# A change to a kernel

A Trainium2 kernel in raw Bass. Each change is traced through the code before it is run; then its result is given, and at the end why.

## The inputs

From the reference program:

~~~python
D_MODEL = 1024
BATCH = 1
SEQ = 256
DEPTH = 1
GRID_W = 64
CTX_LEN = 256
D_MIX = D_MODEL
HEAD_DIM = 64
RW_W = D_MIX // 4
RW_H = RW_W // HEAD_DIM
RW_DH = HEAD_DIM
RW_LW = 64
RW_LA = 64
RW_LG = 128
NA_W = D_MIX // 2
NA_H = NA_W // HEAD_DIM
NA_KR = 8
NA_KC = 16
SC_W = D_MIX - RW_W - NA_W
SC_K = 3
PEER_H = 8
PEER_NKEYS = 128
PEER_N = PEER_NKEYS * PEER_NKEYS
PEER_DQ = 256
PEER_TOPK = 16
PEER_CHUNK = 128
NORM_EPS = 1e-6
GN_EPS = 64e-5
NEG_INF = -1e30
IN_SPLITS = (RW_W, RW_W, RW_W, 2 * RW_LW, 2 * RW_LA, RW_LG, NA_W, NA_W, NA_W, SC_W, SC_W, SC_W)
D_IN = sum(IN_SPLITS)
DEPTH_2 = 4
N_MIXERS = 3
Q_BLK = 128
EPS = 1e-6
NEG = -1e30
FORCE = 1e4
NSA_HEADS = 16
NSA_DK = 64
NSA_KV = 4
NSA_REP = NSA_HEADS // NSA_KV
CMP_LEN = 32
CMP_STRIDE = 16
CMP_HID = 256
SEL_LEN = 64
SEL_TOPK = 16
WIN = 512
NSA_QW = NSA_HEADS * NSA_DK
NSA_KVW = NSA_KV * NSA_DK
NSA_IN = NSA_QW + 6 * NSA_KVW + 3 * NSA_HEADS
SB_HEADS = 16
SB_DH = D_MODEL // SB_HEADS
DIFF_HEADS = 8
D_FF = 2816
def setup_inputs(seed=0):
    out = dict(first_inputs(seed))
    for name, value in second_inputs(seed + 1).items():
        if name != "x":
            out[name + "_2"] = value
    return out
def setup_inputs(seed=0):
    import zlib
    import numpy as np
    out = dict(_drawn_inputs(seed))
    spreads = {}
    factors = {'norm1_g': 5.956,
     'norm2_g': 62.832,
     'rw_w_up': 61.401,
     'rw_a0': 64.0,
     'rw_k_k': 200.0,
     'rw_k_a': 64.0,
     'rw_lnx_g': 200.0,
     'na_rpb': 64.0,
     'diff_subln_g_2': 46.849,
     'rw_w0': 7.281,
     'rw_a_up': 3.614}
    for name, (base, spread) in spreads.items():
        noise = np.random.default_rng([zlib.crc32(name.encode()), seed]).standard_normal(out[name].shape)
        drawn = base * np.exp(spread * noise) if base else spread * noise
        out[name] = jnp.asarray(drawn.astype(out[name].dtype))
    for name, factor in factors.items():
        out[name] = (out[name] * factor).astype(out[name].dtype)
    return out
~~~

## The kernel

This version passes the check below. Parts that the changes do not touch are left out, as marked.

~~~python
from contextlib import ExitStack, contextmanager
import numpy as np
import concourse.bass as bass
from concourse import mybir
F32 = mybir.dt.float32
F32R = mybir.dt.float32r
U32 = mybir.dt.uint32
ALU = mybir.AluOpType
ACT = mybir.ActivationFunctionType
AX = mybir.AxisListType
P = 128
D = 1024
KD = D // P
T = 256
TT = T // P
# ... lines 16 to 22 left out
BANK = 512
# ... lines 24 to 35 left out
REST_COLS, LAYER_COLS = 4 * KD, 9 * KD
# ... lines 37 to 50 left out
        self.sem = sem
        self.base = 0
    def at(self, n):
        return self.base + n
# ... lines 55 to 58 left out
        self.sem = sem
# ... lines 60 to 78 left out
class Core:
# ... lines 80 to 90 left out
        self.w_used = ctx.enter_context(nc.semaphore("w_used"))
        self.a_loaded = [ctx.enter_context(nc.semaphore(f"a_loaded{s}")) for s in range(A_SLOTS)]
        self.a_used = ctx.enter_context(nc.semaphore("a_used"))
        self.hi_made = ctx.enter_context(nc.semaphore("w_hi_made"))
        self.lo_made = ctx.enter_context(nc.semaphore("w_lo_made"))
        self.w_issued = self.w_taken = 0
        self.split_from = self.split_issued = 0
        self.a_issued = self.a_taken = 0
    def semaphore_of(self, name):
        if name not in self.signals:
            self.signals[name] = self.retired.pop() if self.retired else Signal(
                self.ctx.enter_context(self.nc.semaphore(name)))
        return self.signals[name]
    def retire(self, **counts):
        for name, n in counts.items():
            signal = self.signals.pop(name)
            signal.passed(n)
            self.retired.append(signal)
# ... lines 109 to 114 stand in the diff
        pe.wait_ge(self.w_loaded[n % W_SLOTS], (turn + (n // W_SLOTS + 1)) * 16)
    def issue_w(self, sp, take):
        total = self.w_stream.shape[0]
        upto = min(self.w_taken + take + W_SLOTS, total)
        n = self.w_issued
        if n < W_SLOTS:
            for n in range(0, W_SLOTS):
                sp.dma_start(self.ring[:, n, :], self.w_stream[n]).then_inc(self.w_loaded[n], 16)
            n = W_SLOTS
        turns = (upto - n) // W_SLOTS
        if turns > 1:
            with sp.Fori(0, turns, 1) as i:
                for s in range(W_SLOTS):
                    sp.wait_ge(self.w_used, i * W_SLOTS + (n + s - W_SLOTS + 1))
                    src = self.w_stream[bass.ds(i * W_SLOTS + (n + s), 1), :, :]
                    sp.dma_start(self.ring[:, (n + s) % W_SLOTS, :],
                                 src.rearrange("a p n -> p (a n)")).then_inc(
                                     self.w_loaded[(n + s) % W_SLOTS], 16)
# ... lines 133 to 175 left out
    def ring_dots(self, dve, n, cond_row, cols, each):
        for b in each:
# ... lines 178 to 180 left out
            last = dve.tensor_tensor_reduce(rows, rows, cond_row, 1.0, 0.0, ALU.mult, ALU.add, cols[:, b:b + 1])
            if b == 1:
                last.then_inc(self.w_used, 1)
    def load_w(self, sp, n, turn=0):
        sp.wait_ge(self.w_used, turn * W_SLOTS + (n - W_SLOTS + 1))
        src = self.w_stream[bass.ds(turn * W_SLOTS + n, 1), :, :]
        sp.dma_start(self.ring[:, n % W_SLOTS, :], src.rearrange("a p n -> p (a n)")).then_inc(
            self.w_loaded[n % W_SLOTS], 16)
    def load_a(self, sp, n, turn=0):
        sp.wait_ge(self.a_used, turn * A_SLOTS + (n - A_SLOTS + 1))
        src = self.a_stream[bass.ds(turn * A_SLOTS + (n - A_BASE), 1), :, :]
        sp.dma_start(self.a_ring[:, n % A_SLOTS, :], src.rearrange("a p n -> p (a n)")).then_inc(
            self.a_loaded[n % A_SLOTS], 16)
    def mod_dots(self, dve, n, cond_row, cols):
        dve.wait_ge(self.a_loaded[n % A_SLOTS], (n // A_SLOTS + 1) * 16)
        for b in range(2):
            rows = self.a_ring[:, n % A_SLOTS, b * D:(b + 1) * D]
            last = dve.tensor_tensor_reduce(rows, rows, cond_row, 1.0, 0.0, ALU.mult, ALU.add, cols[:, b:b + 1])
# ... lines 199 to 201 left out
        return eng.activation(out, in_, ACT.Copy, scale=scale)
# ... lines 203 to 207 left out
def wide(ap, n):
    return bass.AP(ap.tensor, ap.offset, [list(x) for x in ap.ap] + [[0, n]])
def shape_columns(core, dve, layer, cols, subs):
    for s in subs:
        dve.tensor_copy(core.shift[:, s, :], cols[:, s, 0, :])
        last = dve.scalar_tensor_tensor(out=core.gain[:, s, :], in0=cols[:, s, 1, :], scalar=1.0,
# ... lines 214 to 218 left out
class Tail:
    def __init__(self, core, ctx, post, pre, order, room=None):
        self.core, self.post, self.pre, self.order = core, post, pre, order
# ... lines 222 to 237 left out
    def post_square(self, act, t, half, n):
        core = self.core
        act.wait_ge(self.y_ready.sem, self.y_ready.at(2 * t + half + 1))
        square = self.ss[:, 0, t, half:half + 1]
        act.activation(self.junk[:, half * BANK:(half + 1) * BANK], core.y[:, 2 * t + half, :], ACT.Square,
# ... lines 243 to 251 left out
        core = self.core
# ... lines 253 to 260 left out
        core = self.core
# ... lines 262 to 272 left out
    def scalar(self, act):
        core = self.core
        act.preload_act_table_set("sqrt_and_others")
        seen = [0] * TT
        for i, (t, half) in enumerate(self.order if self.n_post else ()):
            act.wait_ge(self.y_ready.sem, self.y_ready.at(i + 1))
            square = self.ss[:, 0, t, half:half + 1]
            act.activation(self.junk[:, half * BANK:(half + 1) * BANK], core.y[:, 2 * t + half, :], ACT.Square,
# ... lines 281 to 295 left out
        core = self.core
# ... lines 297 to 304 left out
        core = self.core
# ... lines 306 to 309 left out
    def vector(self, dve):
        core = self.core
# ... lines 312 to 314 left out
        for i, (t, half) in enumerate(self.order if self.n_post else ()):
            part = slice(half * BANK, (half + 1) * BANK)
# ... lines 317 to 329 left out
    def scale_rows(self, dve, t, n):
        core = self.core
# ... lines 332 to 335 left out
        for half in range(2):
            part = slice(half * BANK, (half + 1) * BANK)
            dve.tensor_scalar(self.xn[:, t, part], core.x[:, t, part], self.rate[:, 1, t:t + 1], None,
                              ALU.mult).then_inc(self.xn_made.sem, 1)
    def gated(self, dve, t, half, n):
        core = self.core
        part = slice(half * BANK, (half + 1) * BANK)
# ... lines 343 to 347 left out
        core = self.core
# ... lines 349 to 363 left out
        core, done = self.core, self.core.dve_steps.done
# ... lines 365 to 370 left out
    def warm(self, pe, n):
        core = self.core
        row = core.ones_r[:, 0:1]
        for _ in range(n):
            pe.matmul(core.y[:, 0, :], core.ones_r[:], bass.AP(row.tensor, row.offset, [list(row.ap[0]), [0, BANK]]),
                      start=True, stop=True)
    def tensor(self, pe, warm=WARM):
        core = self.core
# ... lines 379 to 438 left out
    core.split_issued = splits.stop
    tail.passed()
FF_TURNS = (FF_STEPS - 3) // 2
MOD_SHARES = ((28, KD), (20, 2 * KD))
def ffn_stage(core, mod_part, post, pre):
# ... lines 444 to 448 left out
    layer, part = mod_part or (0, 0)
    n_mod = MOD_ITEMS // 2 if mod_part is not None else 0
    n_cols, n_gates = MOD_SHARES[part]
    cols = slice(MOD_SHARES[0][0] * part, MOD_SHARES[0][0] * part + n_cols)
    gate_chunks = slice(KD * part, KD * part + n_gates)
# ... lines 454 to 465 left out
    with ExitStack() as ctx:
# ... lines 467 to 481 left out
        def _(sp):
# ... lines 483 to 491 left out
            for m in range(core.w_issued, w_to):
# ... lines 493 to 497 left out
                elif off == 0 and 0 <= pair < (n_mod - A_SLOTS) // 2:
# ... lines 499 to 515 left out
        def _(pe):
# ... lines 517 to 528 left out
            def down_half(s, t, half):
                halves = [w.rearrange("p (m k) n -> p m (k n)", m=2) for w in core.w_halves(down_item(s))]
                for m in range(2):
                    last = in_three(pe, core.y[:, 2 * t + half, :],
                                    [h[:, s % 2, m, t * P:(t + 1) * P] for h in hid],
                                    [w[:, m, half * BANK:(half + 1) * BANK] for w in halves],
# ... lines 535 to 607 left out
        def _(dve):
# ... lines 609 to 618 left out
            def mods(s):
                if s == 0:
                    dve.wait_ge(cond_made.sem, cond_made.at(1))
                for c in (4 * s, 4 * s + 2):
                    dst = core.mod_cols[:, cols][:, c:c + 2] if c < n_cols else gate_cols[:, c - n_cols:c - n_cols + 2]
                    core.mod_dots(dve, a0 + c // 2, cond_row[:], dst)
            def finish_mods():
# ... lines 626 to 630 left out
                done(dve, dve.tensor_tensor(core.mod_cols[:, cols], core.mod_cols[:, cols], bias[:, 0:n_cols], ALU.add))
# ... lines 632 to 657 left out
    core.split_issued = splits.stop
def projections(core, items, units, side=None, split=True, ahead=S_AHEAD, tables=(), led=0, consts=(), beside=None):
# ... lines 660 to 733 left out
    core.split_issued = splits.stop if split else core.split_issued
# ... lines 735 to 737 left out
def across(core, src, item, out, scale=1.0):
    def half(m):
        return (P, lambda w, h, k: w[:, k, m * P:(m + 1) * P], lambda w, h, k: h[:, k, :])
    return (item, [half(0), half(1)], src,
            lambda eng, is_act, bank: put(eng, is_act, out, bank.rearrange("p (m n) -> p m n", m=2), scale))
def along(core, src, item, out, cols=WN):
    def half(t):
        return (P, lambda w, h, k: h[:, k, t * P:(t + 1) * P], lambda w, h, k: w[:, k, :])
    return (item, [half(0), half(1)], src,
            lambda eng, is_act, bank: put(eng, is_act, out,
                                          bank.rearrange("p (t n) -> p t n", t=TT)[:, :, 0:cols]))
def across_twice(core, src, item, out):
    item, halves, _, _ = across(core, src, item, None)
    def copies(eng, is_act, bank):
        pairs = bank.rearrange("p (m n) -> p m n", m=2)
# ... lines 753 to 762 left out
def out_projection(core, src, ahead=S_AHEAD, post=None, pre=None, room=None):
# ... lines 764 to 821 left out
    core.split_issued = splits.stop
LOGITS = 2 * BANK
L_BUFS = 3
HALVES = (slice(0, DH), slice(DH, 2 * DH))
SCORES_AHEAD = 2
def attention(core, ctx, mixer, split=True):
# ... lines 828 to 835 left out
    n_pairs, ways = mixer.pairs, mixer.value_ways
    with ExitStack() as inner:
        L = core.sb(inner, "logits", [P, L_BUFS, mixer.width])
        pT = core.sb(inner, "probs_T", [P, 2, mixer.turned_width])
# ... lines 840 to 846 left out
        def _(pe):
            def score(p):
                if p >= mixer.score_bufs:
                    pe.wait_ge(logits.sem, logits.at(p - mixer.score_bufs + 1))
                for last in mixer.score(pe, p):
                    last.then_inc(scored.sem, 1)
            def turn(p):
                if mixer.weighs:
                    pe.wait_ge(weighed.sem, weighed.at(p + 1))
                else:
                    pe.wait_ge(raised.sem, raised.at(p + 1))
                if p >= mixer.turn_bufs:
                    pe.wait_ge(copied.sem, copied.at(p - mixer.turn_bufs + 1))
                if mixer.turns_in_out and p >= 2:
                    pe.wait_ge(out.sem, out.at(p - 1))
                mixer.turn(pe, p, L[:, p % L_BUFS, :]).then_inc(turned.sem, 1)
            def value(p):
                pe.wait_ge(copied.sem, copied.at(p + 1))
                if p >= 2:
                    pe.wait_ge(out.sem, out.at(p - 1))
                for last in mixer.value(pe, p, pT[:, p % 2, :]):
# ... lines 868 to 879 stand in the diff
            for n in splits:
                core.split_lo(pool, n)
            mixer.beside(pool)
        @block.scalar
        def _(act):
            for n in splits:
                core.split_hi(act, n)
            if not mixer.primes:
                act.preload_act_table_set("exp_and_others")
            mixer.prepare_act(act)
            def prime(p):
                act.wait_ge(scored.sem, scored.at(2 * (p + 1)))
                if p >= 2:
                    act.wait_ge(logits.sem, logits.at(p - 1))
                mixer.prime(act, p).then_inc(primed.sem, 1)
            def exps(p):
                act.wait_ge(logits.sem, logits.at(p + 1))
                b = p % L_BUFS
                mixer.exps(act, p, L[:, b, :], mx[:, b, :], sums[:, b, :]).then_inc(raised.sem, 1)
            def copy(p):
# ... lines 900 to 902 left out
                mixer.copies(act, p, pT[:, p % 2, :]).then_inc(copied.sem, 1)
            def copy_out(p):
                act.wait_ge(valued.sem, valued.at(ways * (p + 1)))
                mixer.out(act, p).then_inc(out.sem, 1)
            if mixer.primes:
                act.preload_act_table_set("natural_log_exp_and_others")
                prime(0)
            for p in range(n_pairs + 2):
                if mixer.primes and p + 1 < n_pairs:
                    prime(p + 1)
                if p < n_pairs:
                    exps(p)
                if 1 <= p <= n_pairs:
# ... lines 916 to 919 left out
        def _(dve):
            def logit(p):
# ... lines 922 to 924 left out
                if mixer.primes:
                    dve.wait_ge(primed.sem, primed.at(p + 1))
                b = p % L_BUFS
                mixer.logits(dve, p, L[:, b, :], mx[:, b, :]).then_inc(logits.sem, 1)
            def weigh(p):
                dve.wait_ge(raised.sem, raised.at(p + 1))
                b = p % L_BUFS
                mixer.weigh(dve, p, L[:, b, :], sums[:, b, :]).then_inc(weighed.sem, 1)
            mixer.prepare(dve, L)
            if mixer.tables and not mixer.masked_scores:
                dve.wait_ge(tables.sem, tables.at(16 * mixer.tables))
            logit(0)
            for p in range(n_pairs):
                if p + 1 < n_pairs:
                    logit(p + 1)
                if mixer.weighs:
                    weigh(p)
    core.split_issued = splits.stop if split else core.split_issued
    scored.passed(2 * n_pairs)
    valued.passed(ways * n_pairs)
    for s in (logits, raised, turned, copied, out):
        s.passed(n_pairs)
    if mixer.weighs:
        weighed.passed(n_pairs)
    if mixer.primes:
        primed.passed(n_pairs)
    tables.passed(16 * mixer.tables)
def causal(t):
    return (t + 1) * P
def alibi(core, h, t):
    return core.alibi[:, h, T - causal(t):T]
class Pairs:
# ... lines 957 to 962 stand in the diff
    turn_bufs = 2
    value_ways = 2
    def at(self, p):
        pair, t = p // TT, p % TT
        return pair, t, slice(t * P, (t + 1) * P), causal(t)
    def bank(self, p, half):
        return self.core.ps[:, 2 * (p % self.score_bufs) + half, :]
    def out_bank(self, p):
        return self.core.ps[:, 6 + p % 2, 0:P]
    def prepare(self, dve, L):
        pass
    def prepare_act(self, act):
        pass
    def beside(self, pool):
        pass
    def finish_maxima(self, dve, mx, last):
        self.core.dve_steps.done(dve, last)
        return dve.tensor_scalar(mx, mx, -1.0, None, ALU.mult)
# ... lines 981 to 986 stand in the diff
    cmp_at = 4 * T
    width = 4 * T + DH
    turned_width = 2 * BANK + P
    def __init__(self, core, ctx):
        self.core = core
        self.qT = core.sb(ctx, "qT", [P, KD, T])
        self.ksT = core.sb(ctx, "ksT", [P, NSA_KV, T])
        self.kwT = core.sb(ctx, "kwT", [P, NSA_KV, T])
        self.vs = core.sb(ctx, "vs", [P, TT, NSA_KV * DH])
        self.vw = core.sb(ctx, "vw", [P, TT, NSA_KV * DH])
        self.gate = core.sb(ctx, "gate", [P, TT, 3 * NSA_HEADS])
        self.kcmpT = core.sb(ctx, "kcmpT", [P, NSA_KV, N_CMP])
        self.vcmp = core.sb(ctx, "vcmp", [DH, NSA_KV, 2 * DH])
        self.oT = core.sb(ctx, "oT", [P, KD, T])
    def prepare(self, dve, L):
        self.core.dve_steps.done(dve, dve.memset(L[:, :, self.cmp_at:], 0.0))
        tables = self.core.semaphore_of("attention_tables")
        dve.wait_ge(tables.sem, tables.at(32))
    def cmp(self, L, half):
        return L[:, self.cmp_at + half * CMP_ROWS:self.cmp_at + half * CMP_ROWS + N_CMP]
    def score(self, pe, p):
        pair, t, tok, n = self.at(p)
        g = pair // 2
        for i, keys in enumerate((self.ksT, self.kwT)):
            for half, part in enumerate(HALVES):
                pe.matmul(self.bank(p, half)[:, i * T:i * T + n], self.qT[part, pair, tok], keys[part, g, 0:n],
# ... lines 1013 to 1015 left out
    def logits(self, dve, p, L, mx):
        core = self.core
        pair, t, _, n = self.at(p)
        for half in range(2):
            h = 2 * pair + half
            for i in range(2):
                c = (2 * half + i) * T
                dve.tensor_tensor_reduce(L[:, c:c + n], self.bank(p, half)[:, i * T:i * T + n], alibi(core, h, t),
# ... lines 1024 to 1028 left out
        _, _, _, n = self.at(p)
# ... lines 1030 to 1036 left out
    def weigh(self, dve, p, L, sums):
        core = self.core
        pair, t, _, n = self.at(p)
# ... lines 1040 to 1042 left out
        rates = bass.AP(sums.tensor, sums.offset, [list(sums.ap[0]), [3, 2], [1, 2], [0, n]])
# ... lines 1044 to 1050 left out
        core = self.core
        _, t, _, _ = self.at(p)
# ... lines 1053 to 1060 left out
    def copies(self, act, p, pT):
        core = self.core
        _, t, _, _ = self.at(p)
        m = 2 * (t + 1) * P
        act.activation(pT[:, 0:2 * BANK].rearrange("p (a n) -> p a n", a=2)[:, :, 0:m], core.ps[:, 4:6, 0:m], ACT.Copy)
        rows = CMP_ROWS + N_CMP
        return act.activation(pT[0:rows, 2 * BANK:], core.ps[0:rows, 6 + p % 2, P:2 * P], ACT.Copy)
    def value(self, pe, p, pT):
        pair, t, _, _ = self.at(p)
        g = pair // 2
        O = self.out_bank(p)
        rows = CMP_ROWS + N_CMP
        pe.matmul(O, self.vcmp[0:rows, g, :], pT[0:rows, 2 * BANK:], start=True, stop=False)
        lasts = [None, None]
        for i, v in enumerate((self.vs, self.vw)):
            for j in range(t + 1):
                for half, part in enumerate(HALVES):
                    at = half * BANK + (i * (t + 1) + j) * P
                    lasts[half] = pe.matmul(O[part], v[:, j, g * DH:(g + 1) * DH], pT[:, at:at + P], start=False,
                                            stop=(i == 1 and j == t))
        return lasts
    def out(self, act, p):
        pair, _, tok, _ = self.at(p)
        return act.activation(self.oT[:, pair, tok], self.out_bank(p), ACT.Copy)
# ... lines 1085 to 1090 stand in the diff
    def __init__(self, core, ctx, lam_init):
        self.core = core
        self.lam_init = lam_init
        self.keep = 1.0 - lam_init
        self.lam_in = core.sb(ctx, "lam_in", [P, 4, DH])
        self.lam_s = core.sb(ctx, "lam_s", [P, 2])
        self.lam_junk = core.sb(ctx, "lam_junk", [P, 2, DH])
        self.qT = core.sb(ctx, "qT", [P, DIFF_HEADS, T])
        self.kT = core.sb(ctx, "kT", [P, DIFF_HEADS, T])
        self.v = core.sb(ctx, "v", [P, TT, D])
        self.lam = core.sb(ctx, "lam", [P, 1])
        self.ss = core.sb(ctx, "diff_ss", [P, TT, DIFF_HEADS])
        self.sq = core.sb(ctx, "sq", [P, TT, D])
        self.o = core.sb(ctx, "o", [P, TT, D])
        self.lam_sums, self.lam_exps = core.semaphore_of("diff_sums"), core.semaphore_of("diff_exps")
    def at(self, p):
        t, h = divmod(p, DIFF_HEADS)
        return h, t, slice(t * P, (t + 1) * P), causal(t)
# ... lines 1109 to 1124 left out
    def score(self, pe, p):
        h, _, tok, n = self.at(p)
        return [pe.matmul(self.bank(p, half)[:, 0:n], self.qT[part, h, tok], self.kT[part, h, 0:n],
                          start=True, stop=True) for half, part in enumerate(HALVES)]
    def logits(self, dve, p, L, mx):
        core = self.core
        h, t, _, n = self.at(p)
        for half in range(2):
            last = dve.tensor_tensor_reduce(L[:, half * T:half * T + n], self.bank(p, half)[:, 0:n],
# ... lines 1134 to 1137 left out
        _, _, _, n = self.at(p)
# ... lines 1139 to 1143 left out
        core = self.core
        _, _, _, n = self.at(p)
# ... lines 1146 to 1153 left out
        core = self.core
        _, t, _, _ = self.at(p)
        for j in range(t + 1):
            last = pe.transpose(core.ps[:, 4 + p % 2, j * P:(j + 1) * P], L[:, j * P:(j + 1) * P], core.ident[:])
        return last
    def copies(self, act, p, pT):
        _, _, _, n = self.at(p)
        return act.activation(pT[:, 0:n], self.core.ps[:, 4 + p % 2, 0:n], ACT.Copy)
    def value(self, pe, p, pT):
        h, t, _, _ = self.at(p)
        for j in range(t + 1):
            last = pe.matmul(self.out_bank(p), pT[:, j * P:(j + 1) * P], self.v[:, j, h * P:(h + 1) * P],
                             start=(j == 0), stop=(j == t))
        return [last]
    def out(self, act, p):
        h, t, _, _ = self.at(p)
        act.activation(self.sq[:, t, h * P:(h + 1) * P], self.out_bank(p), ACT.Square, accum_out=self.ss[:, t, h:h + 1])
        return act.activation(self.o[:, t, h * P:(h + 1) * P], self.out_bank(p), ACT.Copy)
class Stick(Pairs):
# ... lines 1173 to 1178 stand in the diff
    turned_width = 2 * T
    def __init__(self, core, ctx):
        self.core = core
        self.qT = core.sb(ctx, "qT", [P, KD, T])
        self.kT = core.sb(ctx, "kT", [P, KD, T])
        self.v = core.sb(ctx, "v", [P, TT, D])
        self.oT = core.sb(ctx, "oT", [P, KD, T])
        self.soft = core.sb(ctx, "soft", [P, 2, 2, T])
        self.scan = core.sb(ctx, "scan", [P, 2, T])
        self.after = core.sb(ctx, "after", [P, P])
    def scores_of(self, p, n):
        b = 2 * (p % 2)
        return self.core.ps[:, b:b + 2, 0:n]
    def score(self, pe, p):
        pair, _, tok, n = self.at(p)
        if p == 0:
            loaded = self.core.semaphore_of("tables_in")
            pe.wait_ge(loaded.sem, loaded.at(16 * self.tables))
        for half, part in enumerate(HALVES):
            pe.matmul(self.bank(p, half)[:, 0:n], self.qT[part, pair, tok], self.kT[part, pair, 0:n],
                      start=True, stop=False)
        return [pe.matmul(self.bank(p, half)[:, tok], self.core.ident[:], self.after[:], start=False, stop=True)
                for half in range(2)]
    def prime(self, act, p):
        _, _, _, n = self.at(p)
# ... lines 1204 to 1209 left out
        core = self.core
        _, _, _, n = self.at(p)
        soft, scan = self.soft[:, p % 2, :, 0:n], self.scan[:, :, 0:n]
        L = L.rearrange("p (a n) -> p a n", a=2)
        S = self.scores_of(p, n)
# ... lines 1215 to 1222 left out
        _, _, _, n = self.at(p)
        both = L.rearrange("p (a n) -> p a n", a=2)[:, :, 0:n]
        return act.activation(both, both, ACT.Exp)
    def turn(self, pe, p, L):
        core = self.core
        _, t, _, _ = self.at(p)
# ... lines 1229 to 1235 left out
        _, _, _, n = self.at(p)
        return act.activation(pT[:, 0:2 * n], self.core.ps[:, 4 + p % 2, 0:2 * n], ACT.Copy)
    def value(self, pe, p, pT):
        pair, t, _, _ = self.at(p)
# ... lines 1240 to 1249 left out
        pair, _, tok, _ = self.at(p)
# ... lines 1251 to 1257 left out
        core.alibi = core.sb(ctx, "alibi", [P, NSA_HEADS, T])
# ... lines 1259 to 1290 left out
def build_blocks(dve, blk, srcT, pe_col, i, taps):
    for c in taps:
        for up in range(2):
            part = slice(up * DH, (up + 1) * DH)
# ... lines 1295 to 1299 left out
def compress(core, n, blk, w2, srcT, pe_col):
# ... lines 1301 to 1303 left out
    built = core.semaphore_of("cmp_blocks_built")
# ... lines 1305 to 1307 left out
    with ExitStack() as ctx:
# ... lines 1309 to 1314 left out
        def _(dve):
            build_blocks(dve, blk, srcT, pe_col, 1, range(CMP_LEN // 2)).then_inc(built.sem, 1)
# ... lines 1317 to 1319 left out
            for i in range(2):
# ... lines 1321 to 1323 left out
                else:
                    for half, part in enumerate(HALVES):
                        rows = slice(half * CMP_ROWS, half * CMP_ROWS + N_CMP)
                        dve.tensor_copy(n.vcmp[rows, :, part],
                                        core.ps[0:N_CMP, 5, 0:NSA_KV * DH].rearrange("p (g n) -> p g n", g=NSA_KV))
        @block.scalar
        def _(act):
            gate = n.gate[:]
            core.act_steps.done(act, act.activation(gate, gate, ACT.Sigmoid))
            for i in range(2):
                act.wait_ge(hid.sem, hid.at(i + 1))
                for m in range(2):
                    last = act.activation(hT[:, i, m, :], core.ps[:, 2 * i + m, 0:nb], ACT.Gelu_apprx_tanh)
                last.then_inc(act_h.sem, 1)
                if i == 0:
                    for item in splits:
                        core.split_hi(act, item)
        @block.tensor
        def _(pe):
# ... lines 1343 to 1351 stand in the diff
                            last = pe.matmul(core.ps[:, 2 * i + m, 0:nb], w[:, k, m * P:(m + 1) * P],
                                             blk[:, i, part * KD + k, :],
                                             start=(part == 0 and k == 0), stop=(part == 1 and k == KD - 1))
                    last.then_inc(core.w_used, 1)
                pe.wait_ge(core.w_used, item + 1)
                pe.sem_inc(hid.sem, 1)
            for i in range(2):
                pe.wait_ge(act_h.sem, act_h.at(i + 1))
                if i == 0:
                    pe.wait_ge(consts.sem, consts.at(32))
                    for half in range(2):
                        for m in range(2):
                            last = pe.matmul(core.ps[half * DH:(half + 1) * DH, 4, 0:nb], w2[:, 0, m, :],
                                             hT[:, 0, m, :], start=(m == 0), stop=(m == 1))
                else:
                    for g in range(NSA_KV):
                        for m in range(2):
                            last = pe.matmul(core.ps[0:N_CMP, 5, g * DH:(g + 1) * DH],
# ... lines 1370 to 1375 stand in the diff
    for s in (hid, act_h, outs):
        s.passed(2)
def stick_stage(core):
    with ExitStack() as ctx:
        n = Stick(core, ctx)
        units = [across(core, core.h_split, i, n.qT[:, 2 * i:2 * i + 2, :], DH ** -0.5) for i in range(4)]
        units += [across(core, core.h_split, 4 + i, n.kT[:, 2 * i:2 * i + 2, :]) for i in range(4)]
        units += [along(core, core.h_split, 8 + i, n.v[:, :, i * WN:(i + 1) * WN]) for i in range(4)]
        projections(core, 12, units, tables=[(n.after[:], "after")], led=LEAD)
        attention(core, ctx, n)
        out_projection(core, n.oT, 1, 1, 2, [flat(n.qT), flat(n.kT), flat(n.v)])
def diff_stage(core, layer):
    nc = core.nc
    lam_init = 0.8 - 0.6 * float(np.exp(-0.3 * layer))
    consts = core.semaphore_of("diff_consts")
    ss, roots = core.semaphore_of("diff_squares"), core.semaphore_of("diff_roots")
    normed, turned = core.semaphore_of("diff_normed"), core.semaphore_of("diff_turned")
    gained = core.semaphore_of("diff_gained")
    with ExitStack() as ctx:
        n = Diff(core, ctx, lam_init)
        core.alibi = core.sb(ctx, "alibi", [P, NSA_HEADS, T])
# ... lines 1397 to 1401 left out
        projections(core, 12, units, tables=[(core.alibi[:], "alibi")], led=LEAD,
                    consts=[(n.lam_in[:].rearrange("p n d -> p (n d)"), lam_dram.partition_broadcast(P), consts),
                            (g[:], core.io["subln_g"], consts)])
# ... lines 1405 to 1443 left out
def second_block(core):
    taken = {"nsa": 0}
    with ExitStack() as ctx:
        core.start_splits(ctx)
        core.mod_cols = core.sb(ctx, "mod_cols", [P, 6 * KD])
        core.ones_r = core.sb(ctx, "ones_r", [P, P], F32R)
        core.cmp_bias = core.sb(ctx, "cmp_bias", [P, NSA_HEADS, TT, N_CMP])
        core.cmp_valid = core.sb(ctx, "cmp_valid", [P, TT, N_CMP])
        tables = core.semaphore_of("attention_tables")
        with core.nc.Block() as block:
# ... lines 1454 to 1458 left out
            def _(dve):
                ones = core.ones[:, 0:1]
                dve.tensor_copy(core.ones_r[:], bass.AP(ones.tensor, ones.offset, [list(ones.ap[0]), [0, P]]))
        pre_stage(core, 0)
        for layer, kind in enumerate(MIXERS):
# ... lines 1464 to 1468 left out
            elif kind == "stick":
# ... lines 1470 to 1502 left out
    after = np.where(np.arange(P)[None, :] < q, np.float32(0.0), np.float32(NEG))
    return {"alibi": alibi, "cmp_bias": cmp_bias, "cmp_valid": cmp_valid, "after": after,
            "ident": np.eye(P, dtype=np.float32)}
def second_layout(a):
    w = []
    nsa = 0
    for layer, kind in enumerate(MIXERS):
        w += ffn_items(a["ffn_w1_2"][layer, 0], a["ffn_w2_2"][layer, 0])
        if kind == "nsa":
            cols = a["nsa_w_in_2"][nsa]
            main = NSA_HEADS * DH + 6 * NSA_KV * DH
            q, kc, vc, ks, vs, kw, vw = np.split(cols[:, :main], [1024 + 256 * i for i in range(6)], 1)
            gates = cols[:, main:].reshape(D, NSA_HEADS, 3)[:, :, [1, 2, 0]].reshape(D, 3 * NSA_HEADS)
# ... lines 1516 to 1525 left out
    cols = np.concatenate([groups[s, kind] for s in range(3) for kind in range(2)])
    split = MOD_SHARES[0][0] * P
    turn = np.concatenate([cols[:split], groups[0, 2], cols[split:], groups[1, 2], groups[2, 2]])
# ... lines 1529 to 1548 left out
CHUNK = 64
# ... lines 1550 to 1555 left out
def backwards(ap):
    (step, n), = ap.ap[1:]
    return bass.AP(ap.tensor, ap.offset + step * (n - 1), [list(ap.ap[0]), [-step, n]])
def spread(ap, n):
    return bass.AP(ap.tensor, ap.offset, [list(ap.ap[0]), [0, n]] + [list(x) for x in ap.ap[1:]])
# ... lines 1561 to 1598 left out
def rw_tile_stage(core, rw, a, t, mods):
# ... lines 1600 to 1606 left out
    with ExitStack() as ctx:
# ... lines 1608 to 1629 left out
        def part(d):
            return slice(d * DH, (d + 1) * DH)
        def hd(h):
            return slice(h * DH, (h + 1) * DH)
        def map_bank(d, c):
            return (4 * d + 3, RW_W) if c == d else (4 * d + 2, 0)
        tok = slice(t * P, (t + 1) * P)
        first = core.w_taken
        def dots(dve, upto):
            while mods.done_here < upto:
                i, b = divmod(mods.done_here, 2)
                at = 2 * (PROJ_ITEMS + TILE_ITEMS * t + i)
                core.ring_dots(dve, first + i, mods.row[:], mods.cols[:, at:at + 2], (b,))
# ... lines 1643 to 1678 left out
        def _(dve):
# ... lines 1680 to 1708 left out
            for g in range(groups):
                for d in range(2):
                    dve.wait_ge(w["tri"][d].sem, w["tri"][d].at(2 * g + 2))
                    mask = rw.masks[:, d, g, :]
                    every = bass.AP(mask.tensor, mask.offset, [list(mask.ap[0]), [0, 2], [0, RW_H], list(mask.ap[1])])
# ... lines 1714 to 1747 left out
            for d in range(2):
# ... lines 1749 to 1755 left out
                if is_x:
                    x = t - TT
                    for c in range(2):
                        bank, at = map_bank(d, c)
                        ch = slice(c * CHUNK, (c + 1) * CHUNK)
                        dve.tensor_tensor(rw.qT[part(d), x, :, ch], heads(core.ps[part(d), bank, at:at + RW_W]),
# ... lines 1762 to 1769 left out
        def _(pe):
# ... lines 1771 to 1793 left out
            for g in range(groups):
                pe.wait_ge(s["turn1_out"].sem, s["turn1_out"].at(3 + g))
                for i in (2 * g, 2 * g + 1):
                    src, dst = ((1, 0), (2, 0), (1, 3), (2, 3))[i]
                    for h in range(RW_H):
                        at = (i % 2) * RW_W + h * DH
                        for d, c in ((0, 0), (1, 1), (0, 1), (1, 0)):
                            ch = slice(c * CHUNK, (c + 1) * CHUNK)
# ... lines 1802 to 1805 left out
            def by_chunk(dst, stationary, moving, done):
                for h in range(RW_H):
                    for c in range(2):
                        ch = slice(c * CHUNK, (c + 1) * CHUNK)
# ... lines 1810 to 1838 left out
            for d in range(2):
                pe.wait_ge(w["mg_out"][d].sem, w["mg_out"][d].at(1))
                if is_x:
                    for h in range(RW_H):
                        for c in range(2):
                            ch = slice(c * CHUNK, (c + 1) * CHUNK)
                            bank, at = map_bank(d, c)
                            pe.matmul(core.ps[part(d), bank, at + h * DH:at + (h + 1) * DH], mg[ch, d, h, 0:DH],
                                      tri[ch, d, 2, h, :], start=True, stop=True)
                    for h in range(RW_H):
                        for c in range(2):
                            ch = slice(c * CHUNK, (c + 1) * CHUNK)
                            pe.matmul(core.ps[ch, 4 * d + 3, hd(h)], tri[ch, d, 3, h, :], a.v[ch, t, hd(h)],
                                      start=True, stop=False)
                        for c in range(2):
                            ch = slice(c * CHUNK, (c + 1) * CHUNK)
                            pe.matmul(core.ps[ch, 4 * d + 3, hd(h)], tri[ch, d, 2, h, :], mg[ch, d, h, DH:P],
                                      start=False, stop=True)
                for h in range(RW_H):
                    for c in range(2):
                        ch = slice(c * CHUNK, (c + 1) * CHUNK)
                        pe.matmul(core.ps[part(d), 4 * d + c, hd(h)], mg[ch, d, h, 0:DH], bx[ch, 0, h, d, :],
                                  start=True, stop=True)
                for h in range(RW_H):
                    for c in range(2):
                        ch = slice(c * CHUNK, (c + 1) * CHUNK)
                        dst = core.ps[part(d), 4 * d + c, RW_W + h * DH:RW_W + (h + 1) * DH]
                        pe.matmul(dst, bx[ch, 1, h, d, :], a.v[ch, t, hd(h)], start=True, stop=False)
                    for c in range(2):
                        ch = slice(c * CHUNK, (c + 1) * CHUNK)
# ... lines 1869 to 1883 left out
def rw_chain_stage(core, rw, m):
# ... lines 1885 to 1891 left out
    def part(d):
        return slice(d * DH, (d + 1) * DH)
    with nc.Block() as block:
# ... lines 1895 to 1911 left out
        def _(pe):
            pe.transpose(core.y[0:in_rest, 0, 0:P], m.cols[:].rearrange("p v k -> p (v k)"), core.ident[:])
# ... lines 1914 to 2019 left out
GRID = 64
NA_KC = 16
PROJ1 = 14
class Mod1:
    def __init__(self, core, ctx):
        self.gain = core.sb(ctx, "gain1", [P, 2, KD])
        self.shift = core.sb(ctx, "shift1", [P, 2, KD])
        self.cols = core.sb(ctx, "cols1", [P, 4, KD])
def opening_stage(core, m, cond_rows, hT, hcT, xn, xc, rows, loads):
# ... lines 2029 to 2033 left out
    roots, scaled = core.semaphore_of("open_roots"), core.semaphore_of("open_scaled")
# ... lines 2035 to 2038 left out
    with ExitStack() as ctx:
# ... lines 2040 to 2046 left out
        def _(sp):
# ... lines 2048 to 2057 left out
            for row, name in zip(cond_rows, ("cond1_row", "cond2_row")):
                sp.dma_start(row[:], core.io[name].partition_broadcast(P)).then_inc(rows_in.sem, 16)
# ... lines 2060 to 2062 left out
        def _(act):
# ... lines 2064 to 2073 left out
            act.activation(rows[:, 0:2 * BANK].rearrange("p (c n) -> p c n", c=2), core.ps[0:2, 0:2, :],
# ... lines 2075 to 2081 left out
            for row in cond_rows:
                act.activation(row[:], row[:], ACT.Silu)
        @block.vector
        def _(dve):
# ... lines 2086 to 2103 left out
            dve.tensor_copy(rows[:, 2 * BANK:].rearrange("p (c n) -> p c n", c=2),
# ... lines 2105 to 2119 left out
        def _(pe):
# ... lines 2121 to 2131 left out
            for k in range(KD):
                pe.wait_ge(core.a_loaded[k % A_SLOTS], (k // A_SLOTS + 1) * 16)
                for c in range(M_COLS // BANK):
                    last = pe.matmul(core.ps[0:2, c, :], cond[:, k, :],
                                     core.a_ring[:, k % A_SLOTS, c * BANK:(c + 1) * BANK],
# ... lines 2137 to 2147 left out
    core.retire(x_in=16, ctx_in=16, ident_in=16, cond_in=16, mod1_consts=32, cond_rows_in=48, cond_made=1,
                open_means=2, open_roots=2, open_scaled=2 * TT, open_turned=KD, open_kept=KD // 2,
                open_rows_out=2, open_cols_in=1, open_shaped=1)
# ... lines 2151 to 2164 left out
def first_projections(core, a, hT, hcT, side):
    def unit_g(item):
        return (item, [(P, lambda w, h, k: w[:, k, 0:P], lambda w, h, k: h[:, k, :])], [hT],
                lambda eng, is_act, bank: put(eng, is_act, a.gT[:], bank[:, 0:T]))
# ... lines 2169 to 2181 left out
    projections(core, PROJ1, units, side, split=False)
class Neighbours(Pairs):
# ... lines 2184 to 2188 left out
        self.core, self.a, self.outT = core, a, outT
# ... lines 2190 to 2209 left out
    def score(self, pe, p):
        pair, _, tok, _ = self.at(p)
        return [pe.matmul(self.bank(p, half), self.a.qT[part, pair, tok], self.a.kT[part, pair, :],
                          start=True, stop=True) for half, part in enumerate(HALVES)]
    def logits(self, dve, p, L, mx):
        pair, t, _, _ = self.at(p)
        for half in range(2):
            S = self.bank(p, half)
# ... lines 2218 to 2231 left out
        both = L.rearrange("p (a n) -> p a n", a=2)
        return dve.tensor_tensor(both, both, wide(sums[:, 0:2], 2 * T), ALU.mult)
    def turn(self, pe, p, L):
        core = self.core
# ... lines 2236 to 2243 left out
        pair, _, _, _ = self.at(p)
# ... lines 2245 to 2254 left out
        pair, _, tok, _ = self.at(p)
        return act.activation(self.outT[:, 2 + pair, tok], self.out_bank(p), ACT.Copy)
def mask_neighbours(core, pool, bias, loaded):
    pool.wait_ge(loaded.sem, loaded.at(16))
    for half in range(P // GRID):
        part = slice(half * GRID, (half + 1) * GRID)
# ... lines 2261 to 2271 left out
        attention(core, ctx, Neighbours(core, ctx, a, outT), split=False)
# ... lines 2273 to 2292 left out
    core.retire(rw_consts=RW_CONSTS)
def mixed_stage(core, m):
# ... lines 2295 to 2297 left out
    with ExitStack() as ctx:
# ... lines 2299 to 2303 left out
        def _(dve):
            do = lambda ins: core.dve_steps.done(dve, ins)
            dve.wait_ge(rows_in.sem, rows_in.at(16))
            for i in range(2 * TT):
                t, part = i // 2, slice((i % 2) * BANK, (i % 2 + 1) * BANK)
# ... lines 2309 to 2364 left out
def peer_stage(core, m):
# ... lines 2366 to 2377 left out
    with ExitStack() as ctx:
# ... lines 2379 to 2425 left out
        def _(pool):
            for n in range(EXPERTS):
# ... lines 2428 to 2437 left out
                pool.indirect_dma_start(rows(slot), None, core.io["experts"],
                                        bass.IndirectOffsetOnAxis(ap=idx[:, n // UNIT, at:at + 1], axis=0)).then_inc(
                                            landed[slot].sem, 16)
        @block.tensor
        def _(pe):
# ... lines 2443 to 2467 left out
            for b in range(BATCHES):
                for n in range(PER_BATCH * b, PER_BATCH * (b + 1)):
# ... lines 2470 to 2473 left out
                    for half in range(2):
                        last = pe.matmul(core.y[:, 2 * t + half, :], diag[:, b % G_BATCHES, n % PER_BATCH, :],
                                         rows(n % G_SLOTS)[:, D + half * BANK:D + (half + 1) * BANK],
# ... lines 2477 to 2516 left out
        def _(dve):
            def choose(h):
# ... lines 2519 to 2522 left out
                def top16(values, out, out_i, n):
                    for half in range(2):
                        cols = slice(8 * half, 8 * half + 8)
                        for r in range(n):
                            last = dve.max(out[:, r, cols], values[:, r, :])
# ... lines 2528 to 2530 left out
                        for r in range(n):
                            last = dve.max_index(out_i[:, r, cols], out[:, r, cols], values[:, r, :])
# ... lines 2533 to 2535 left out
                        if half == 0:
                            for r in range(n):
                                last = dve.match_replace(values[:, r, :], out[:, r, cols], values[:, r, :], -3e38)
# ... lines 2539 to 2618 left out
            def finish(t, batches):
                dve.wait_ge(pe_freed.sem, pe_freed.at(rows_of_pe(PER_BATCH * batches)))
                dve.wait_ge(dve_freed.sem, dve_freed.at(rows_of_dve(PER_BATCH * batches)))
                for half in range(2):
                    part = slice(half * BANK, (half + 1) * BANK)
# ... lines 2624 to 2659 left out
class Modulation:
    def __init__(self, core, ctx):
        self.row = core.sb(ctx, "cond2_row", [P, D])
        self.cols = core.sb(ctx, "mod_cols1", [P, REST_COLS + LAYER_COLS])
# ... lines 2664 to 2666 left out
        self.core, self.m = core, m
        self.last_item = core.w_taken + RW_ITEMS
    def finish(self, dve):
        core, m, cols = self.core, self.m, self.cols
# ... lines 2671 to 2673 left out
        done(dve, dve.tensor_tensor(cols[:], cols[:], self.bias[:], ALU.add))
        rest = cols[:, 0:REST_COLS].rearrange("p (v k) -> p v k", v=4)
        by_sub = cols[:, REST_COLS:].rearrange("p (s a k) -> p s a k", s=3, a=3)
        shape_columns(core, dve, 0, by_sub, range(3))
        dve.tensor_tensor(core.gate_cols[:], by_sub[:, :, 2, :], core.norm_post[:], ALU.mult)
        done(dve, dve.tensor_copy(m.cols[:], rest))
        dve.scalar_tensor_tensor(out=m.cols[:, 2, :], in0=rest[:, 2, :], scalar=1.0, in1=self.g[:],
                                 op0=ALU.add, op1=ALU.mult)
def first_block(core):
    with ExitStack() as ctx:
        m = Mod1(core, ctx)
        core.hT = core.sb(ctx, "hT", [P, KD, T])
        with ExitStack() as s1:
# ... lines 2687 to 2694 left out
            cols, bias, g = mods.cols, mods.bias, mods.g
# ... lines 2696 to 2709 left out
            opening_stage(core, m, (cond_row, mods.row), core.hT, hcT, room[:, 0], room[:, 1],
# ... lines 2711 to 2717 left out
            def work(dve):
                dve.wait_ge(core.a_used, MOD1_FIRST)
                for i in range(PROJ_ITEMS):
                    row = cond_row[:] if 2 * i < REST_COLS else mods.row[:]
                    core.mod_dots(dve, MOD1_FIRST + i, row, cols[:, 2 * i:2 * i + 2])
# ... lines 2723 to 2738 left out
        core.h2 = core.sb(ctx, "h2", [P, TT, D])
        core.final_g = core.sb(ctx, "final_g", [P, D])
# ... lines 2741 to 2743 left out
def first_layout(a):
# ... lines 2745 to 2754 left out
    row, col = tok // GRID, tok % GRID
    dr = row[None, :] - row[:, None] + 7
# ... lines 2757 to 2763 left out
    row = s % CHUNK
    for d in range(2):
        before = (s > t) if d else (s < t)
        cums[:, d, 0] = ((before | (s == t)) & same) * np.float32(LOG_DECAY)
        cums[:, d, 1] = (before & same) * np.float32(LOG_DECAY)
        before = (row > col) if d else (row < col)
        masks[:, d, 0] = before
        masks[:, d, 1] = before | (row == col)
        for level in range(LEVELS):
            half = 1 << level
            masks[:, d, 2 + level] = before & (row // (2 * half) == col // (2 * half)) & (row // half != col // half)
# ... lines 2775 to 2778 left out
    small = {
# ... lines 2780 to 2786 left out
        "rw_masks": masks, "rw_cums": cums, "rw_eye": (row == col).astype(np.float32), "chunk_sum": chunk_sum,
# ... lines 2788 to 2835 left out
def build_program(nc, io, out, mod_rows):
    with ExitStack() as ctx:
        core = Core(nc, ctx)
        core.mod_rows = mod_rows
        core.gates_in = core.semaphore_of("gates_in")
        core.io = io
        core.w_stream, core.a_stream = io["w_stream"], io["a_stream"]
        core.m_stream, core.t_stream = io["m_stream"], io["t_stream"]
        core.ps = ctx.enter_context(nc.psum_tensor("ps", [P, BANKS, BANK], F32))
        core.y = core.ps[:, 4:8, :]
        core.ring = core.sb(ctx, "w_ring", [P, W_SLOTS, ITEM])
        core.x = core.sb(ctx, "x", [P, TT, D])
        core.cond = core.sb(ctx, "cond2", [P, KD])
        core.ident = core.sb(ctx, "identity", [P, P])
        core.ones = core.sb(ctx, "ones", [P, 1])
        core.eps = core.sb(ctx, "eps", [P, 1])
        core.shift = core.sb(ctx, "shift", [P, 3, KD])
        core.gain = core.sb(ctx, "gain", [P, 3, KD])
        core.gate_cols = core.sb(ctx, "gate_cols", [P, 3, KD])
        core.norm_pre = core.sb(ctx, "norm_pre", [P, DEPTH, 3, KD])
        core.norm_post = core.sb(ctx, "norm_post", [P, 3, KD])
        core.gates = core.sb(ctx, "gates", [P, 3, D])
# ... lines 2858 to 2878 left out
~~~

## The check

Each version is built for the chip and then run in the instruction-level simulator with its race detector on. The run must end, and the outputs must be finite and agree with the reference within bounds. A version can fail by a data race, a semaphore race, a deadlock, NaN or inf, wrong values, a read of memory that it has not written, or a refusal by the build. The simulator fills memory that was never written with NaN and refuses most reads of bytes that still belong to an earlier tile.

## Change 1, to the kernel above

~~~diff
--- before.py
+++ after.py
@@ -109,6 +109,15 @@
     def sb(self, ctx, name, shape, dtype=F32, side=None):
         self.serial += 1
         return ctx.enter_context(self.nc.sbuf_tensor(f"{name}_{self.serial}", shape, dtype, side=side))
+    def keep_busy(self, pe, n, cols=slice(2 * P, BANK)):
+        if not n:
+            return
+        row = self.ones_r[:, 0:1]
+        out = self.ps[:, 7, cols]
+        for _ in range(n):
+            pe.matmul(out, self.ones_r[:],
+                      bass.AP(row.tensor, row.offset, [list(row.ap[0]), [0, cols.stop - cols.start]]),
+                      start=True, stop=True)
     def w_item(self, n):
         return self.ring[:, n % W_SLOTS, :].rearrange("p (k n) -> p k n", k=KD)
     def w_wait(self, pe, n, turn=0):
@@ -868,12 +877,20 @@
                     last.then_inc(valued.sem, 1)
             for p in range(SCORES_AHEAD):
                 score(p)
+                core.keep_busy(pe, mixer.fill_scores[p])
             for p in range(n_pairs):
                 if p + SCORES_AHEAD < n_pairs:
+                    if p:
+                        core.keep_busy(pe, mixer.fill_steps[p % TT])
                     score(p + SCORES_AHEAD)
                 if p >= 1:
+                    if p + SCORES_AHEAD >= n_pairs:
+                        core.keep_busy(pe, mixer.fill_last)
                     value(p - 1)
+                elif mixer.fill_first:
+                    core.keep_busy(pe, mixer.fill_first)
                 turn(p)
+            core.keep_busy(pe, mixer.fill_last)
             value(n_pairs - 1)
         @block.gpsimd
         def _(pool):
@@ -957,6 +974,9 @@
     primes = False
     weighs = True
     masked_scores = False
+    fill_scores = (0, 0)
+    fill_steps = (0, 0)
+    fill_first = fill_last = 0
     tables = 0
     turns_in_out = False
     score_bufs = 2
@@ -981,6 +1001,8 @@
 class NSA(Pairs):
     tables = 1
     turns_in_out = True
+    fill_scores = (6, 8)
+    fill_last = 4
     score_bufs = 1
     turn_bufs = 1
     pairs = NSA_HEADS // 2 * TT
@@ -1085,6 +1107,8 @@
 class Diff(Pairs):
     tables = 1
     value_ways = 1
+    fill_scores = (0, 3)
+    fill_first = 8
     pairs = DIFF_HEADS * TT
     width = 2 * T
     turned_width = T
@@ -1173,6 +1197,10 @@
     primes = True
     weighs = False
     masked_scores = True
+    fill_scores = (0, 3)
+    fill_steps = (3, 3)
+    fill_first = 6
+    fill_last = 4
     tables = 1
     pairs = D // P * TT
     width = 2 * T
@@ -1343,9 +1371,10 @@
             for i in range(2):
                 for part in range(2):
                     item = first + 2 * i + part
+                    if i == 1 and part == 0:
+                        core.keep_busy(pe, 8, slice(0, BANK))
+                        pe.wait_ge(built.sem, built.at(1))
                     core.w_wait(pe, item)
-                    if i == 1 and part == 0:
-                        pe.wait_ge(built.sem, built.at(1))
                     w = core.w_item(item)
                     for k in range(KD):
                         for m in range(2):
@@ -1370,6 +1399,7 @@
                                              hT[:, 1, m, g * N_CMP:(g + 1) * N_CMP], w2[:, 1, m, :],
                                              start=(m == 0), stop=(m == 1))
                 last.then_inc(outs.sem, 1)
+            core.keep_busy(pe, 2, slice(0, BANK))
     core.split_issued = splits.stop
     consts.passed(32)
     built.passed(1)
~~~

### Trace

1. The hunks, in order.
- H1, `keep_busy`: new helper; `n` matmuls on TensorE, reading `self.ones_r`, writing `self.ps[:, 7, cols]` (default columns 256:512), `start=True, stop=True`, no wait, no increment.
- H2, `attention` tensor block: `keep_busy` after each early `score`, before later scores, before the tail `value` calls, and before `turn(0)`. Touches bank 7.
- H3, `Pairs`: all fill counts default to 0.
- H4, `NSA`: `fill_scores = (6, 8)`, `fill_last = 4`.
- H5, `Diff`: `fill_scores = (0, 3)`, `fill_first = 8`.
- H6, `Stick`: `fill_scores = (0, 3)`, `fill_steps = (3, 3)`, `fill_first = 6`, `fill_last = 4`.
- H7, `compress`: 8 fills over all of bank 7; `built` wait and `w_wait` swap order.
- H8, `compress`: 2 fills over all of bank 7 at the end of the tensor block.

2. H1, operands. `lhsT` is `ones_r` [128, 128] F32R; the moving operand is `[[row step, 128], [0, width]]`, width 256 or 512; the output is fp32 PSUM inside one bank (1024 or 2048 bytes per partition). TensorE may read SBUF and write PSUM. `ones_r` is written by `dve.tensor_copy(core.ones_r[:], ...)` in the first `Block` of `second_block`, before `pre_stage(core, 0)`. `Neighbours` runs in `first_block`, where `ones_r` is not yet defined; its counts are the defaults of H3 as far as printed, and `if not n: return` leaves before the name is touched. The name is safe.

3. Users of bank 7 in `attention`. `out_bank(p)` is `ps[:, 6 + p % 2, 0:P]`, so odd `p` uses bank 7, columns 0:128. NSA also turns into `core.ps[0:rows, 6 + p % 2, P:2 * P]`, which `copies` reads on ScalarE. Score banks are at most 3; turn banks are 4 and 5. Columns 256:512 are disjoint from these bytes. The Trainium skill, page "PSUM — Partial Sum Buffer", states that two engines on one bank and quadrant at once collide even at disjoint columns. The fills cover all 128 partitions, so each one needs an order against every ScalarE read of bank 7.

4. Do the fills break an accumulation group? `start=True` clears the written-bits of the whole bank. In H2 every fill sits between whole calls of `score`, `value` and `turn`. `Diff.value` opens with `start=(j == 0)` and ends inside the call; `NSA.value` opens with `start=True` and ends inside the call; `Stick.score` accumulates in banks 0 to 3. The body of `Stick.value` is left out. No printed group in bank 7 spans a fill.

5. Diff. Fills: 3 after `score(1)`, 8 at `p == 0` before `turn(0)`; `fill_steps` and `fill_last` are 0. The first ScalarE read of bank 7 is `out(1)`, behind `act.wait_ge(valued.sem, valued.at(ways * (p + 1)))`, which `value(1)` raises later on TensorE. The Trainium skill, page "TensorE: Matmul & The Clock Gate", states that matmuls start and end in program order, so that increment follows the fills. Closed within the block.

6. NSA, opening fills. 6 after `score(0)`, 8 after `score(1)`. They precede `turn(1)` and `value(1)`, whose increments gate the bank 7 reads. Same closure as step 5.

7. NSA, tail. `n_pairs = 16 // 2 * 2 = 16`, `SCORES_AHEAD = 2`, so `fill_last` runs at `p = 14`, `p = 15` and after the loop.
- Waits passed before the fill at `p = 14`: `turn(13)` waited `copied.at(13)` and `out.at(12)`; `value(12)` waited `copied.at(13)` and `out.at(11)`; `score(15)` waited `logits.at(15)`. So TensorE knows `copies(0..12)` and `out(0..11)` are complete.
- `turn(13)` increments `turned`; ScalarE then runs `copies(13)`, whose last line reads `core.ps[0:rows, 6 + 13 % 2, P:2 * P]`, bank 7.
- TensorE next issues 4 fills into bank 7, columns 256:512, with no wait. Its wait for that copy, `pe.wait_ge(copied.sem, copied.at(p + 1))` = `copied.at(14)` in `value(13)`, comes after the fills.
- Could `logits.at(15)` carry the order? It was passed before `turn(13)` was issued, and `copies(13)` reads what `turn(13)` writes, so it cannot imply that copy's completion.
- Could `turned` order the fills before the copy? The wait in `copy` is left out, but `turned` reaches 14 on an instruction issued before the fills, so that count says nothing about them.
- The ScalarE read of bank 7 and the fills share quadrant 0 at least and nothing orders them.

8. NSA, `p = 15` and after. `value(13)` raised `valued`; `out(13)` reads bank 7, columns 0:128. `turn(14)` waits `out.at(13)`, covering `out(12)` only. The fill at `p = 15` is therefore unordered with `out(13)`; `out.at(14)` is waited only in `turn(15)`. After the loop, `copies(15)` reads bank 7 again, and `copied.at(16)` is waited in `value(15)`, after the fills. Two further unordered pairs.

9. Stick. `pairs = 8 * 2 = 16`. `fill_steps` gives 3 fills at `p = 1..13`. Lines 1251 to 1257, where its `out` reads PSUM, are left out, and an override of `out_bank` there cannot be seen. With the inherited `out_bank`: at `p = 2`, `value(1)` writes bank 7; at `p = 3` the fills come first; `turn(2)` waits only `raised` and `copied.at(1)`, and `out.at(2)` is waited in `value(3)` at `p = 4`. The pair repeats at every odd `p`. This is possible rather than shown, and step 7 does not need it.

10. H7. The swap keeps both waits ahead of the matmuls of `item`; the increment of `built` comes from VectorE's `build_blocks`, and no printed line makes it depend on the fills. No cycle arises. Printed PSUM users in `compress` are banks `2 * i + m` (0 to 3), 4 and 5; bank 7 has none. `hid` is raised after `pe.wait_ge(core.w_used, item + 1)`, and the fills come after that for `i == 0`, so counts stay the same.

11. H8. The 2 fills follow `last.then_inc(outs.sem, 1)`; VectorE reads bank 5 then, a different bank. The next block's fills are TensorE writes to the same bank in program order, full array, no row tiles. `core.y` spans banks 4 to 7, and whether a value there lives across `compress` or `attention` lies in lines left out.

12. Weighing. The build should accept the operands, semaphore counts are unchanged, and no printed data is overwritten, so refusal, deadlock and wrong values are unlikely. The fills are plainly meant to keep the array warm while results stay right. What remains is the unordered TensorE write and ScalarE read of bank 7 in NSA at `p = 14`, `p = 15` and the tail, missing its order on every schedule, with Stick's odd trips a possible later repeat. The bytes are disjoint, so the finding depends on the check treating the bank as the unit, which it names. The forecast is a PSUM bank conflict, first at `copies(13)` against `fill_last` in the first NSA layer.

Verdict before the run: it fails with a data race (chance of passing: 36 in 100).

### Result

The version failed with a data race.

~~~text
PsumBankConflict: PSUM bank conflict (core 0): Activation READ(ps) and the earlier PE WRITE(ps) both use PSUM bank 7, partitions 0-31, and nothing orders them: the earlier instruction is PE instruction #5258 and engine Activation is only synchronized with PE instructions through #5254.
Prior Instruction I-11750 :  PE Matmult out=[dt.float32@ps_set+3840:[[4096, 128], [1, 256]]] in=[dt.float32r@ones_r_131_set:[[128, 128], [0, 256]], dt.float32r@ones_r_131_set:[[128, 128], [1, 128]]] start_tensor_calc=True stop_tensor_calc=True tile_size=(128, 128) tile_position=(0, 0) 
Current Instruction I-11995 : ACT Activation out=[dt.float32@probs_T_169_set+2176:[[2304, 47], [1, 128]]] in=[dt.float32@ps_set+3712:[[4096, 47], [1, 128]], 0, 1, 0] func=ActivationFunctionType.Copy  update:S[open_roots]++1
~~~

## Trying a fix

Step 7 found this: the read at 3712, 47 rows, is `copies(13)` in bank 7; PE #5258, writing at 3840, is the last of NSA's four `fill_last` matmuls after #5254, likely `turn(13)`'s last. Steps 8 and 9 name its repeats; all need a drained bank.

~~~diff
--- before.py
+++ after.py
@@ -110,9 +110,9 @@
         self.serial += 1
         return ctx.enter_context(self.nc.sbuf_tensor(f"{name}_{self.serial}", shape, dtype, side=side))
-    def keep_busy(self, pe, n, cols=slice(2 * P, BANK)):
+    def keep_busy(self, pe, n, cols=slice(2 * P, BANK), bank=7):
         if not n:
             return
         row = self.ones_r[:, 0:1]
-        out = self.ps[:, 7, cols]
+        out = self.ps[:, bank, cols]
         for _ in range(n):
             pe.matmul(out, self.ones_r[:],
@@ -882,14 +882,15 @@
                 if p + SCORES_AHEAD < n_pairs:
                     if p:
-                        core.keep_busy(pe, mixer.fill_steps[p % TT])
+                        core.keep_busy(pe, mixer.fill_steps[p % TT], bank=4 + p % 2)
                     score(p + SCORES_AHEAD)
                 if p >= 1:
-                    if p + SCORES_AHEAD >= n_pairs:
-                        core.keep_busy(pe, mixer.fill_last)
+                    if mixer.fill_last and p + SCORES_AHEAD >= n_pairs:
+                        pe.wait_ge(logits.sem, logits.at(n_pairs))
+                        core.keep_busy(pe, mixer.fill_last, bank=0)
                     value(p - 1)
                 elif mixer.fill_first:
                     core.keep_busy(pe, mixer.fill_first)
                 turn(p)
-            core.keep_busy(pe, mixer.fill_last)
+            core.keep_busy(pe, mixer.fill_last, bank=0)
             value(n_pairs - 1)
         @block.gpsimd
~~~

Tail fills write bank 0 after `logits.at(n_pairs)`, the count that already frees score banks; score(15) is issued before it, so no cycle is seen. Stick's fills use bank `4 + p % 2`: `value(p - 2)` waited for `copies(p - 2)`, and `turn(p)` follows. Opening fills precede every bank 7 read. The left-out bodies of `Stick.turn` and `Stick.value` are the remaining risk, a modest one. Chance of passing: 86 in 100.

The patched version passed the check.

The run confirms that the check finds no conflict once the tail fills use bank 0 behind `logits.at(n_pairs)` and Stick's step fills use bank `4 + p % 2`; neither move was run alone, and nothing was run on a chip. The patch cures the fault. It gives up an overlap: `value(13)` now also waits for `logits(15)`. "is `copies(13)`" is a reading: the message gives no `p`. What `Stick.turn` and `Stick.value` write stays unseen.

## Why change 1 failed

The rule is in the message and in the Trainium skill, page "PSUM — Partial Sum Buffer": two engines on one bank and quadrant need an order, even at disjoint columns.

Unchanged, NSA's pass through `attention` wrote bank 7 only behind the `copied` and `out` waits that cover its earlier readers.

On a chip an overlap in time raises `PSUM_COLLISION` and can corrupt the read, per that page (not run).

The trace in hindsight. Step 7 decided it, with step 3's bank rule. Step 12's "which it names" has no support in the printed check, which names no PSUM bank; only the message does. The result settles step 12's doubt: the message goes by bank and partitions, not by columns. Step 8's "only in `turn(15)`" is not exact: `value(15)` waits `out.at(14)` too, but both waits come after the fill at `p = 15`, so its pair stands. The failing run stopped there, so step 8's pairs and step 9's Stick pairs were not shown by a run; the patched version takes both sets of fills out of bank 7. Step 9 rested on left-out lines of Stick's `out`, step 2 on Neighbours' unprinted attributes, step 11 on unprinted `core.y` users. The H7 and H8 fills stay in bank 7 in the patched version, which passed, in line with steps 10 and 11.

To carry over. For any added matmul, filler or not, list every ScalarE and VectorE access to the chosen PSUM bank in the 32-partition quadrants it writes, not just to the chosen columns. Check at each site, tail trips included, that each such access is ordered either before the matmul or after it.
